# A change to a kernel

A Trainium2 kernel in Tile. Each change is traced through the code before it is run; then its result is given, and at the end why.

## The inputs

From the reference program:

~~~python
D_MODEL = 2048
BATCH = 1
SEQ = 256
DEPTH = 4
N_MIXERS = 3
EPS = 1e-6
BLOCK = 128
NEG_INF = -1e30
N_BUCKETS = 32
MAX_DISTANCE = 128
N_BIAS_HEADS = 32
MEM_LEN = 256
MEM_HEADS = 4
MEM_HEAD_DIM = 256
MEM_WIDTH = MEM_HEADS * MEM_HEAD_DIM
SELF_WIDTH = D_MODEL
BRANCH_WIDTH = SELF_WIDTH + MEM_WIDTH
A_HEADS = 16
A_Q_LORA = 1536
A_KV_LORA = 512
A_NOPE = 128
A_ROPE = 64
A_V = 128
ROPE_THETA = 10000.0
A_IN = A_Q_LORA + A_KV_LORA + A_ROPE + MEM_WIDTH + BRANCH_WIDTH
B_HEADS = N_BIAS_HEADS
B_KV_HEADS = 4
B_HEAD_DIM = 64
IDX_HEADS = 16
IDX_DIM = 64
IDX_TOPK_MAX = 256
B_IN = (B_HEADS * B_HEAD_DIM + 2 * B_KV_HEADS * B_HEAD_DIM + IDX_HEADS * IDX_DIM
        + IDX_DIM + IDX_HEADS + MEM_WIDTH + BRANCH_WIDTH)
C_HEADS = N_BIAS_HEADS
C_KV_HEADS = 4
C_HEAD_DIM = 64
WINDOW = 128
C_IN = C_HEADS * C_HEAD_DIM + 2 * C_KV_HEADS * C_HEAD_DIM + MEM_WIDTH + BRANCH_WIDTH
N_A = (DEPTH + 2) // 3
N_B = (DEPTH + 1) // 3
N_C = DEPTH // 3
_drawn_inputs = setup_inputs
def setup_inputs(seed: int = 0) -> dict:
    key = jax.random.key(seed)
    ks = jax.random.split(key, 16)
    nrm = jax.random.normal
    f32 = jnp.float32
    return {
        "x": nrm(ks[0], (BATCH, SEQ, D_MODEL), f32),
        "mem": nrm(ks[1], (BATCH, MEM_LEN, D_MODEL), f32),
        "norm_in": 1.0 + 0.02 * nrm(ks[2], (DEPTH, D_MODEL), f32),
        "final_norm": 1.0 + 0.02 * nrm(ks[3], (D_MODEL,), f32),
        "mem_norm": 1.0 + 0.02 * nrm(ks[4], (D_MODEL,), f32),
        "rel_bias": 0.2 * nrm(ks[5], (N_BUCKETS, N_BIAS_HEADS), f32),
        "w_in_a": nrm(ks[6], (N_A, D_MODEL, A_IN), f32) * D_MODEL ** -0.5,
        "a_q_norm": 1.0 + 0.02 * nrm(ks[7], (N_A, A_Q_LORA), f32),
        "w_uq": nrm(ks[8], (N_A, A_Q_LORA, A_HEADS * (A_NOPE + A_ROPE)), f32) * A_Q_LORA ** -0.5,
        "a_kv_norm": 1.0 + 0.02 * nrm(ks[9], (N_A, A_KV_LORA), f32),
        "w_ukv": nrm(ks[10], (N_A, A_KV_LORA, A_HEADS * (A_NOPE + A_V)), f32) * A_KV_LORA ** -0.5,
        "w_in_b": nrm(ks[11], (N_B, D_MODEL, B_IN), f32) * D_MODEL ** -0.5,
        "w_in_c": nrm(ks[12], (N_C, D_MODEL, C_IN), f32) * D_MODEL ** -0.5,
        "c_sinks": nrm(ks[13], (N_C, C_HEADS), f32),
        "w_mem_kv": nrm(ks[14], (DEPTH, D_MODEL, 2 * MEM_WIDTH), f32) * D_MODEL ** -0.5,
        "w_out": nrm(ks[15], (DEPTH, BRANCH_WIDTH, D_MODEL), f32) * BRANCH_WIDTH ** -0.5,
    }
def setup_inputs(seed=0):
    import zlib
    import numpy as np
    out = dict(_drawn_inputs(seed))
    spreads = {}
    factors = {'norm_in': 3.601,
     'final_norm': 2.943,
     'mem_norm': 8.0,
     'a_q_norm': 8.0,
     'a_kv_norm': 8.0,
     'c_sinks': 5.247}
    for name, (base, spread) in spreads.items():
        noise = np.random.default_rng([zlib.crc32(name.encode()), seed]).standard_normal(out[name].shape)
        drawn = base * np.exp(spread * noise) if base else spread * noise
        out[name] = __import__('jax').numpy.asarray(drawn.astype(out[name].dtype))
    for name, factor in factors.items():
        out[name] = (out[name] * factor).astype(out[name].dtype)
    return out
~~~

## The kernel

This version passes the check below. Parts that the changes do not touch are left out, as marked.

~~~python
import math
from contextlib import ExitStack
import concourse.bass as bass
import concourse.tile as tile
from concourse import mybir
from concourse._compat import with_exitstack
F32 = mybir.dt.float32
F32R = mybir.dt.float32r
I32 = mybir.dt.int32
AF = mybir.ActivationFunctionType
OP = mybir.AluOpType
AX = mybir.AxisListType
P = 128
S = 256
D = 2048
EPS = 1e-6
NEG = -1e30
TAKEN = -3e38
BIG = 3e38
A_QL, A_KVL, A_ROPE, A_NOPE = 1536, 512, 64, 128
MEMW = 1024
ST = 2
N_TAB = 384
# ... lines 24 to 29 stand in the diff
    nc = tc.nc
    depth = len(kinds)
    cst = ctx.enter_context(tc.tile_pool(name="cst", bufs=1))
    wp = ctx.enter_context(tc.tile_pool(name="wp", bufs=1))
    act = ctx.enter_context(tc.tile_pool(name="act", bufs=1))
    wk = ctx.enter_context(tc.tile_pool(name="wk", bufs=1))
    ps = ctx.enter_context(tc.tile_pool(name="ps", bufs=1, space=bass.MemoryType.PSUM))
    dr = ctx.enter_context(tc.tile_pool(name="dr", bufs=1, space=bass.MemoryType.DRAM))
    def misc(name, dt=F32):
        return ps.tile([P, 512], dt, name=name, tag="mp", bufs=4)
    def tmp(name, n=512, dt=F32):
        return wk.tile([P, n], dt, name=name, tag=f"t{n}", bufs=3)
    def small(name, n, dt=F32, bufs=None):
        return wk.tile([P, n], dt, name=name, tag=f"s{n}" if bufs is None else name,
                       bufs=bufs or 6)
    def f32(ap):
        return ap.bitcast(F32)
    def copy_act(o, i, scale=1.0):
        return nc.scalar.activation(o, i, AF.Copy, scale=scale)
    def split(hi, lo, src):
        copy_act(hi, src)
        nc.vector.tensor_sub(lo, src, f32(hi))
    behind = []
    waiting = []
    def split_in_order(hi, lo, src):
        with ExitStack() as held:
            for ins in behind:
                held.enter_context(tc.issue_after(ins))
            one = copy_act(hi, src)
            two = nc.vector.tensor_sub(lo, src, f32(hi))
        behind[:] = [one.ins, two.ins]
    x = cst.tile([P, 2, D], F32, name="x")
    ident = cst.tile([P, P], F32, name="ident")
    gvec = cst.tile([P, P], F32, name="gvec")
    mT = [act.tile([P, 2, 4, S], F32R, name="mT", tag=f"big{c}") for c in range(4)]
    raw_in = {}
# ... lines 66 to 72 left out
    def scaled(q, gcol, raw, k0=0, k1=4, pin=False):
        for k in range(k0, k1):
            g = gvec[:, gcol + k:gcol + k + 1]
            one = copy_act(q[:, 0, k, :], raw[:, k, :], scale=g)
            if pin:
                tc.keep_in_program_order(one)
# ... lines 79 to 81 left out
    features_in("mem", "xT", 4, a["c_memT"], 0, 0, 1)
    ones = cst.tile([P, P], F32, name="ones")
    nc.vector.memset(ones, 1.0)
    idle = misc("idle")
# ... lines 86 to 95 left out
    def x_rows(c):
        cs = slice(c * 1024, (c + 1) * 1024)
        tc.keep_in_program_order(nc.gpsimd.dma_start(
            x[:, :, cs], a["x"].rearrange("b (t p) d -> p t (b d)", p=P)[:, :, cs]))
# ... lines 100 to 112 left out
    def bias_tables():
        oh = wk.tile([32, N_TAB], F32, name="oh", tag="t512", bufs=3)
        tc.keep_in_program_order(nc.gpsimd.dma_start(oh, a["c_onehot"]))
        rb = wk.tile([32, 32], F32, name="rb", tag="rb", bufs=1)
        tc.keep_in_program_order(nc.gpsimd.dma_start(rb, a["rel_bias"]))
        pt = misc("pt")
        nc.tensor.matmul(pt[:32, :N_TAB], rb, oh, start=True, stop=True)
        room = act.tile([P, 2, 4, S], F32, name="tb", tag="y", bufs=1)
        for v in range(2):
            mk = wk.tile([32, N_TAB], F32, name=f"mk{v}", tag="t512", bufs=3)
# ... lines 123 to 130 left out
    def rsqrt_mean(dst, ssq, n):
        m = ssq.shape[-1]
        v = small("rv", m)
        nc.vector.tensor_scalar(v, ssq, 1.0 / n, EPS, op0=OP.mult, op1=OP.add)
# ... lines 135 to 137 left out
        nc.vector.tensor_scalar(i1, i0, -1.0, float(0x5F3759DF), op0=OP.mult, op1=OP.add)
        y = i1.bitcast(F32)
        for it in range(3):
# ... lines 141 to 145 left out
            nc.vector.scalar_tensor_tensor(y2, w, 1.5, y, op0=OP.add, op1=OP.mult)
            y = y2
    def spread(dst, cols):
        pr = misc("spr")
        for t in range(2):
            dg = wk.tile([P, S], F32, name="dg", tag="e", bufs=4)[:, :P]
# ... lines 152 to 157 left out
    def stage(w, k0, m, cols, feed=None):
        n = cols[1] if len(cols) == 2 else cols[1] * cols[4]
        wr = wp.tile([P, ST * 512], F32, name="wr", tag="wr", bufs=WR)
        src = w[k0 * P:(k0 + m) * P, :].rearrange("(k p) n -> p k n", p=P)
        dst = wr[:, :m * n].rearrange("p (k n) -> p k n", k=m)
        if feed is not None:
            for k in range(m):
                feed(k0 + k, 1)
                tc.keep_in_program_order(
                    nc.sync.dma_start(dst[:, k, :], src[:, k, cols[0]:cols[0] + n]))
        elif len(cols) == 2:
            nc.sync.dma_start(dst, src[:, :, cols[0]:cols[0] + n])
        else:
            c0, r, step, off, width = cols
            for k in range(m):
                nc.sync.dma_start(dst[:, k, :].rearrange("p (r c) -> p r c", r=r),
                                  src[:, k, c0:c0 + r * step].rearrange("p (r c) -> p r c", r=r)
                                  [:, :, off:off + width])
        return wr, n
    def parts_of(wr, n, piece=None, ahead=None):
        wh = wp.tile([P, ST * 512], F32R, name="wh", tag="wh", bufs=3)
        wl = wp.tile([P, ST * 512], F32R, name="wl", tag="wl", bufs=3)
        for c in range(0, n, piece or n):
            at = slice(c, c + (piece or n))
            if ahead is not None:
                ahead(c // piece)
            split_in_order(wh[:, at], wl[:, at], wr[:, at])
        return wh, wl
    def accumulators(name):
        return ps.tile([P, 2, 512], F32, name=f"acc_{name}", tag="acc", bufs=2)
    def rows_of_two(y, w, k0, staged):
        accs = [accumulators("wo") for c in range(2)]
        for s in range(0, 4, ST):
# ... lines 191 to 193 left out
            for c in range(2):
                wr, n = staged.pop(0) if staged else stage(w, k0 + s, ST, (c * 512, 512))
                wh, wl = parts_of(wr, ST * n)
# ... lines 197 to 208 left out
    def rows_step(acc, xt, s, kts, wh, wl, n, late=None):
# ... lines 210 to 231 left out
    def first_two(nm, w, one, two, late=None):
        accs = [accumulators(name) for name, c0, n in (one, two)]
        halves = accs[1][:].rearrange("p j (v s) -> p j v s", v=2)
        def piece(which, s, m=ST):
            name, c0, n = which
            wr, n = stage(w, s, m, (c0, n))
            return parts_of(wr, m * n)
        for c in range(4):
            s = 4 * c
            a0 = piece(one, s)
            nm.place(c)
            a1 = piece(one, s + ST)
            if late is not None:
                for v in range(2):
                    tc.keep_in_program_order(copy_act(late[:, s:s + 4, v * 64:v * 64 + 64],
# ... lines 247 to 249 left out
            if two[2] == 512:
                b0, b1 = piece(two, s), piece(two, s + ST)
                rows_step(accs[1], nm.at, s, 16, *b0, 512, late)
                rows_step(accs[1], nm.at, s + ST, 16, *b1, 512, late)
            else:
                columns_step([halves[:, j] for j in range(2)], nm.at, s, 16, *piece(two, s, 2 * ST))
        return accs[0], accs[1] if two[2] == 512 else halves
    def rows_by(xt, kts, w, k0, cols, name, hooks={}, opening=None, between={}, late=None):
        acc = accumulators(name)
        n = cols[1] if len(cols) == 2 else cols[1] * cols[4]
        step = 4 if n <= 256 else ST
        for s in range(0, kts, step):
            if opening and s >= 4:
                opening(s, step)
            wr, n = stage(w, k0 + s, step, cols, opening if opening and s < 4 else None)
            if opening:
                hooks[s][0]()
            wh, wl = parts_of(wr, step * n, n if opening and s < 8 else None,
                              hooks[s][1] if opening and s < 4 else None)
            with ExitStack() as held:
                for f in between.get(s, ()):
                    ins = f()
                    if ins is not None:
                        held.enter_context(tc.issue_after(ins))
                for k in range(step):
                    q = xt[(s + k) // 4]
                    at = slice(k * n, (k + 1) * n)
                    if late is not None:
                        late_rows(acc, late, s + k, kts, wh[:, at], wl[:, at], n)
                    for t in range(0 if late is None else 1, 2):
                        xh, xl = (q[:, v, (s + k) % 4, t * P:(t + 1) * P] for v in range(2))
                        first, last = s + k == 0, s + k == kts - 1
                        nc.tensor.matmul(acc[:, t, :n], xh, wh[:, at], start=first, stop=False)
                        nc.tensor.matmul(acc[:, t, :n], xh, wl[:, at], start=False, stop=False)
                        nc.tensor.matmul(acc[:, t, :n], xl, wh[:, at], start=False, stop=last)
            for f in () if opening else hooks.get(s, ()):
                f()
        return acc
    def columns_by(xt, kts, w, k0, cols, name, hooks={}, apart=False):
        if apart:
            acc = [misc(f"acc_{name}")[:].rearrange("p (v s) -> p v s", v=2) for j in range(2)]
        else:
            whole = accumulators(name)[:].rearrange("p j (v s) -> p j v s", v=2)
            acc = [whole[:, j] for j in range(2)]
        step = 2 * ST
        for s in range(0, kts, step):
            wr, n = stage(w, k0 + s, step, cols)
            wh, wl = parts_of(wr, step * n)
# ... lines 298 to 310 left out
    def total(acc):
        z = wk.tile([P, 2, S], F32, name="z", tag="z", bufs=2)
        copy_act(z, acc[:, :, 1, :])
        nc.vector.tensor_add(z, z, acc[:, :, 0, :])
        return z
    def head_parts(dst, acc):
        z = wk.tile([P, 2, S], F32, name="zl", tag="z", bufs=2)
        if isinstance(acc, list):
            at = [(dst[:, :, j], z[:, j], acc[j]) for j in range(2)]
            for d, zj, q in at:
                one = copy_act(d[:, 0], q[:, 0, :])
            for d, zj, q in at:
                nc.vector.tensor_sub(zj, q[:, 0, :], f32(d)[:, 0])
                two = nc.vector.tensor_add(d[:, 1], zj, q[:, 1, :])
            return one.ins, two.ins
        one = copy_act(dst[:, 0], acc[:, :, 0, :])
        nc.vector.tensor_sub(z, acc[:, :, 0, :], f32(dst)[:, 0])
        two = nc.vector.tensor_add(dst[:, 1], z, acc[:, :, 1, :])
        return one.ins, two.ins
    class Norm:
# ... lines 331 to 334 left out
        def chunk(self, c):
            if self.layer == 0:
                self.room()
                scaled(self.at[-1], 64 + c * 4, raw_in["x", c, "at"], pin=True)
            else:
                T = act.tile([P, 2, 512], F32, name="xt", tag="aux", bufs=AUX)
            for t in range(2):
                src = x[:, t, c * 512:(c + 1) * 512]
                if self.layer:
                    turned(T[:, t], src, 4)
                one = square_sum(self.ss[:, t * 4 + c:t * 4 + c + 1], src)
                if self.layer == 0:
                    tc.keep_in_program_order(one)
            if self.layer:
                raw = raw_tile("xR")[:]
                fetched(raw.rearrange("p (t w) -> p t w", t=8), stored(T), 4, nc.sync.dma_start)
                self.raw.append(raw.rearrange("p (t m b) -> p t m b", m=4, b=32))
        def room(self):
            self.at.append(act.tile([P, 2, 4, S], F32R, name="xT", tag="xT", bufs=4))
        def place(self, c):
# ... lines 355 to 357 left out
            for k in range(4):
                g = gvec[:, 64 + self.layer * 16 + c * 4 + k:65 + self.layer * 16 + c * 4 + k]
                hi, lo = (self.at[c][:, v, k].rearrange("p (t b) -> p t b", b=32) for v in range(2))
                one = tc.keep_in_program_order(copy_act(hi, self.raw[c][:, :, k], scale=g))
                two = nc.vector.scalar_tensor_tensor(lo, self.raw[c][:, :, k], g, f32(hi),
                                                     op0=OP.mult, op1=OP.subtract)
            behind.extend((one.ins, two.ins))
        def finish(self):
            s2 = small("xs2", 2)
            nc.vector.tensor_reduce(s2, self.ss.rearrange("p (t c) -> p t c", t=2), AX.X, OP.add)
# ... lines 368 to 373 left out
            self.half = wk.tile([P, S], F32, name="half", tag="half", bufs=1)
# ... lines 375 to 378 left out
    mv = [[dr.tile([P, 2, 2, 512], F32R, name=f"mv{i}{p}") for p in range(2)] for i in range(depth)]
    def memory():
# ... lines 381 to 384 left out
        def rows_in(c):
            q = act.tile([P, 2, 512], F32, name="mrow", tag="pq", bufs=PQ)
            mrow.append(q)
            tc.keep_in_program_order(nc.sync.dma_start(
                q, a["mem"].rearrange("b (t p) d -> p t (b d)", p=P)[:, :, c * 512:(c + 1) * 512]))
        def squares(c):
            for t in range(2):
                square_sum(mss[:, t * 4 + c:t * 4 + c + 1], mrow[c][:, t, :])
        def scales():
            s2 = small("ms2", 2)
            nc.vector.tensor_reduce(s2, mss.rearrange("p (t c) -> p t c", t=2), AX.X, OP.add)
            rsqrt_mean(mrstd, s2, D)
            nc.vector.tensor_scalar(m16, mrstd, 0.0625, None, op0=OP.mult)
        def loaded(c, k0, k1):
            features_in("mem", "xT", 4, a["c_memT"], c, k0, k1)
        def first(s):
            c, k = s // 4, s % 4
            if s == 14:
                rows_in(0)
            if s >= 4:
                scaled(mT[c], 4 * c, raw_in["mem", c, "at"], k, k + 2)
        def early(k):
            scaled(mT[0], 0, raw_in["mem", 0, "at"], k, k + 1)
        def second(s):
            if s < 6:
                rows_in(1 + s // 2)
            if 4 <= s < 10:
                squares((s - 4) // 2)
            if s == 12:
                squares(3)
                scales()
                values(0, 0, held.pop())
        def values(i, p_, acc):
            v = [act.tile([P, 2, 512], F32R, name="mv", tag="aux", bufs=AUX) for z in range(2)]
            for t in range(2):
                sc = mrstd[:, t:t + 1]
                copy_act(v[0][:, t, :], acc[:, t], scale=sc)
                nc.vector.scalar_tensor_tensor(v[1][:, t, :], acc[:, t], sc, f32(v[0])[:, t, :],
# ... lines 423 to 451 stand in the diff
                        f()
                acc = rows_by(mT, 16, w, 0, (p_ * 512, 512), "mk",
                              {k: [lambda k=k: second(k)] for k in range(0, 14, 2)} if start else {6: [job]})
                T = act.tile([P, 2, 512], F32, name="mkT", tag="pq", bufs=PQ)
                for t in range(2):
                    rows_ = wk.tile([P, 512], F32, name="mkz", tag="z", bufs=2)
                    copy_act(rows_, acc[:, t], scale=m16[:, t:t + 1])
                    turned(T[:, t], rows_, 4)
                d = mk[i][p_]
                for b in range(4):
                    nc.gpsimd.dma_start(
                        bass.AP(tensor=d.tensor, offset=d.offset + b * P,
                                ap=[[1024, 32], [512, 2], [32 * 1024, 4], [1, P]]),
                        T[b * 32:(b + 1) * 32].rearrange("q t (j e) -> q t j e", j=4))
                if start:
                    late_constants()
                job()
        assert not jobs
    def turned(T, rows_, n):
        return nc.vector.transpose(T.rearrange("p (j m b) -> p m j b", j=n, b=32),
                            rows_.rearrange("p (m j b) -> p m j b", j=n, b=32))
    def stored(T):
        size = T.shape[2]
        d = dr.tile([2, P, size], F32, name="placed", tag=f"placed{size}", bufs=4)
        nc.gpsimd.dma_start(d.rearrange("t p w -> p t w"), T)
        return d, size
    def placed(raw, T, n):
        fetched(raw, stored(T), n, nc.gpsimd.dma_start)
    def fetched(raw, at, n, start):
        d, size = at
        w = size // n
        for j in range(4):
            start(raw[j * 32:(j + 1) * 32],
                  bass.AP(tensor=d.tensor, offset=d.offset + (j % n) * w,
                          ap=[[size, 32], [32 * size, 8], [1, w]]))
    def in_order(*args):
# ... lines 488 to 490 left out
    def raw_tile(name):
        return act.tile([P, 1024], F32, name=name, tag="pq", bufs=PQ)
    def transposed(dst, srcs, n=P, late=False):
        for i0 in range(0, len(srcs), 4):
            i1 = min(len(srcs), i0 + 4)
            tp = misc("tr", F32R)
            for i in range(i0, i1):
                nc.tensor.transpose(tp[:, (i - i0) * n:(i - i0 + 1) * n], srcs[i], identr[:n, :n])
            copy_act(dst(i0, i1), f32(tp)[:, :(i1 - i0) * n].rearrange("p (j c) -> p j c", c=n)[:, :, 64 * late:])
    def gate(nm, w, c0, hooks):
        gT = None
        for h in range(2):
            z = total(columns_by(nm.at, 16, w, 0, (c0 + h * S, S), "g", hooks[h]))
# ... lines 504 to 508 left out
            nc.vector.scalar_tensor_tensor(th, th, 1.0, z, op0=OP.add, op1=OP.mult)
        return gT
    def gate_by_rows(nm, w, c0, hooks={}, between={}):
        acc = rows_by(nm.at, 16, w, 0, (c0, 512), "gr", hooks, None, between)
        gT = act.tile([P, 8, 4, 32], F32, name="gTr", tag="gT", bufs=1)
        d = dr.tile([2, P, 512], F32, name="turned", tag="turned", bufs=4)
        for t in range(2):
            z = wk.tile([P, 512], F32, name="zg", tag="z", bufs=2)
            copy_act(z, acc[:, t], scale=nm.col("halves", t))
            th = tmp("th")
            nc.scalar.activation(th, z, AF.Tanh)
            nc.vector.scalar_tensor_tensor(th, th, 1.0, z, op0=OP.add, op1=OP.mult)
# ... lines 521 to 528 left out
    def gated(y, o, gT, j):
        yt = wk.tile([P, 512], F32, name="yt", tag="yt", bufs=1)
# ... lines 531 to 537 left out
        split(y[:, 0, j:j + 2, :], y[:, 1, j:j + 2, :], y3)
    def paired(y, o, gT, j):
        def by_rows(q):
            return q.rearrange("p n (t b) -> p t n b", b=32)
        yt = wk.tile([P, 512], F32, name="yt", tag="yt", bufs=1)[:].rearrange("p (t n b) -> p t n b", n=2, b=32)
        nc.vector.tensor_mul(yt, o.rearrange("p (t n b) -> p t n b", n=2, b=32), gT[:, :, j:j + 2, :])
        split(by_rows(y[:, 0, j:j + 2, :]), by_rows(y[:, 1, j:j + 2, :]), yt)
    def normalized(e, r, n):
        copy_act(e[:, :n], e[:, :n], scale=r)
    class Turn:
        def __init__(self, n, planes, raw=None, room=None):
# ... lines 549 to 552 left out
            if room is None:
                room = wk.tile([P, 768], F32, name="T", tag="T", bufs=3)
            self.T = room[:, :self.size].rearrange("p (m j n b) -> p m j n b", m=m, j=4, n=n)
        def add(self, s, es):
            for t, e in enumerate(es):
                at = [i for i, (k, u) in enumerate(self.planes) if u == t]
                step = at[1] - at[0] if len(at) > 1 else 1
                nc.vector.transpose(self.T[:, at[0]:at[-1] + 1:step, :, s, :], e[:, :len(at) * P].rearrange(
                    "p (m j b) -> p m j b", m=len(at), j=4))
        def send(self):
# ... lines 563 to 565 left out
            if self.raw is None:
                self.raw = wk.tile([P, 768], F32R, name="pL", tag="pL", bufs=3)
# ... lines 568 to 573 left out
        def parts(self):
            n = 512
            pH = wk.tile([P, 768], F32R, name="pH", tag="T", bufs=3)[:, :n]
            tc.keep_in_program_order(copy_act(pH, f32(self.raw)[:, :n]))
            nc.vector.tensor_sub(self.raw[:, :n], f32(self.raw)[:, :n], f32(pH))
            return pH, self.raw
    class Sums:
        def __init__(self, turns, sums, whole=False):
            self.turns, self.sums, self.whole = turns, sums, whole
        def steps(self, y, gT, hold=False):
# ... lines 584 to 586 left out
            def summed(z):
                last, finish = self.sums(z, y, gT, p_s[z])
                if hold and z == 1:
                    waiting.append(finish)
                else:
                    finish()
                return last
            return [lambda: parts(0), lambda: summed(0), lambda: parts(1), lambda: summed(1)]
    def masked_softmax(score, bias, scale=None, nsk=None):
        es = []
        mn, sm = small("mn", 2), small("sm", 2)
        for b in range(2):
            n = (b + 1) * P
            sp = score(b)
            e = u = wk.tile([P, S], F32, name="u", tag="e", bufs=4)
# ... lines 602 to 605 left out
            nc.vector.tensor_tensor_reduce(u[:, :n], sp[:, :n], bi, -1.0,
                                           nsk if nsk is not None else BIG,
                                           op0=OP.add, op1=OP.min, accum_out=mn[:, b:b + 1])
# ... lines 609 to 616 left out
            es.append(e)
# ... lines 618 to 631 left out
    def memory_loads(i, part):
        raw = act.tile([P, 1024], F32R, name="mkr", tag="pq", bufs=PQ)
        v = [act.tile([P, 2, 512], F32R, name="mvr", tag="aux", bufs=AUX) for z in range(2)]
        (nc.gpsimd.dma_start if part else in_order)(f32(raw[:]), mk[i][part])
        for h in range(2):
            if part:
                nc.gpsimd.dma_start(v[h], mv[i][part][:, h])
            else:
                in_order(f32(v[h][:]), f32(mv[i][part][:, h]))
        return raw, v
    def memory_project(nm, i, w, mq0, g0, part, steps, deferred, loaded=None, begun=None):
        qT, kT = [], []
        raw, v = loaded or memory_loads(i, part)
        def keys():
            hi = act.tile([P, 1024], F32R, name="mkh", tag="pq", bufs=PQ)
            tc.keep_in_program_order(copy_act(hi, f32(raw)))
            nc.vector.tensor_sub(raw, f32(raw), f32(hi))
            kT.extend(z.rearrange("p (t m b) -> p t m b", m=4, b=32) for z in (hi[:], raw[:]))
        for h in range(2):
            if part == 0:
                hooks = ({}, {4: [] if begun is not None else steps[:1]})[h]
            elif deferred:
# ... lines 654 to 658 left out
            acc = begun if h == 0 and begun is not None else columns_by(
                nm.at, 16, w, 0, (mq0 + part * 512 + h * 256, 256), "mq", hooks)
            q = act.tile([P, 2, 2, S], F32R, name="mqT", tag="pq", bufs=PQ)
            head_parts(q, acc)
            qT.append(q)
        if begun is not None:
            hooks = {4: steps}, {}
        elif deferred:
# ... lines 667 to 670 left out
    def memory_attend(nm, kT, v, qT):
        ws = []
        for h in range(2):
# ... lines 674 to 676 left out
            for b in range(2):
                sp = misc("msp")
# ... lines 679 to 681 left out
                for n_, (l, r_) in enumerate(seq):
# ... lines 683 to 686 left out
                e = wk.tile([P, S], F32, name="e", tag="e", bufs=4)
                nc.scalar.activation(e, sp[:, :S], AF.Exp, bias=ms[:, :1], scale=nm.col("rstd", b),
                                     accum_out=sm[:, b:b + 1])
                es.append(e)
# ... lines 691 to 694 left out
            turn.add(0, es)
            ws.append(turn.send())
        def sums(h, y, gT, p_s):
            pH, pL = p_s
            o = misc("mo")
            for j in range(2):
                c = (2 * h + j) * P
                seq = [(v[z][:, t, c:c + P], p_[:, t * S:(t + 1) * S])
                       for t in range(2) for z, p_ in ((0, pH), (0, pL), (1, pH))]
                for n_, (l, r_) in enumerate(seq):
                    one = nc.tensor.matmul(o[:, j * S:(j + 1) * S], l, r_, start=n_ == 0, stop=n_ == 5)
            return one.ins, lambda: gated(y, o, gT, 2 * h)
        return Sums([ws[:1], ws[1:]], lambda h, y, gT, p_s: sums(h, y, gT, p_s[0]))
    def rope(dst, src, t, n):
        cb = cos[:, t, None, :].to_broadcast([P, n, A_ROPE])
        q = A_ROPE // 2
        rot = wk.tile([P, 4, A_ROPE], F32, name="rot", tag="rot", bufs=1)[:, :n]
# ... lines 712 to 715 left out
    class Latent:
        def __init__(self, nm, i, j):
# ... lines 718 to 720 left out
            self.g0 = self.mq0 + MEMW
        def first(self):
# ... lines 723 to 727 left out
            def q_rows(c, acc):
                T = act.tile([P, 2, 512], F32, name="cqT", tag="pq", bufs=PQ)
                gots.append(raw_tile("cqR")[:].rearrange("p (t m b) -> p t m b", m=4, b=32))
                for t in range(2):
                    rows_ = wk.tile([P, 512], F32, name="cqz", tag="z", bufs=2)
                    copy_act(rows_, acc[:, t])
                    square_sum(ss[:, t * 3 + c:t * 3 + c + 1], rows_)
                    turned(T[:, t], rows_, 4)
                placed(gots[c].rearrange("p t m b -> p t (m b)"), T, 4)
            def kv_parts():
                for k in range(4):
                    g = gvec[:, 56 + j * 4 + k:57 + j * 4 + k]
                    hi, lo = (self.cT[3][:, v, k].rearrange("p (t b) -> p t b", b=32) for v in range(2))
                    tc.keep_in_program_order(copy_act(hi, raw[:, :, k], scale=g))
                    nc.vector.scalar_tensor_tensor(lo, raw[:, :, k], g, f32(hi), op0=OP.mult, op1=OP.subtract)
                tc.keep_in_program_order(copy_act(self.kr[:, 0], kraw))
                nc.vector.tensor_sub(self.kr[:, 1], kraw, f32(self.kr)[:, 0])
            def q_parts(c):
                for k in range(4):
                    g = gvec[:, 32 + j * 12 + 4 * c + k:33 + j * 12 + 4 * c + k]
                    hi, lo = (self.cT[c][:, v, k].rearrange("p (t b) -> p t b", b=32) for v in range(2))
                    tc.keep_in_program_order(copy_act(hi, gots[c][:, :, k], scale=g))
                    nc.vector.scalar_tensor_tensor(lo, gots[c][:, :, k], g, f32(hi), op0=OP.mult, op1=OP.subtract)
            for c, acc in enumerate(first_two(nm, w, ("cq", 0, 512), ("cq", 512, 512))):
                q_rows(c, acc)
            acc1 = rows_by(nm.at, 16, w, 0, (A_QL, 288), "kva")
            rows_ = act.tile([P, 2, 512], F32, name="ckv", tag="aux", bufs=AUX)
            for t in range(2):
                copy_act(rows_[:, t, :288], acc1[:, t, :288], scale=nm.col("rstd", t))
            acc2 = rows_by(nm.at, 16, w, 0, (A_QL + 288, 288), "kvb")
            ks = small("kss", 2, bufs=2)
            self.kr = act.tile([P, 2, S], F32R, name="kr", tag="kr", bufs=1)
            T = wk.tile([P, 2, A_ROPE], F32, name="krT", tag="krT", bufs=1)
            for t in range(2):
                copy_act(rows_[:, t, 288:], acc2[:, t, :224], scale=nm.col("rstd", t))
                square_sum(ks[:, t:t + 1], rows_[:, t, :])
                raw = wk.tile([P, S], F32, name="krw", tag="e", bufs=4)
                copy_act(raw[:, :A_ROPE], acc2[:, t, 224:288], scale=nm.col("rstd", t))
                kr = wk.tile([P, 1, A_ROPE], F32, name="krr", tag="krr", bufs=1)
                rope(kr, raw[:, None, :A_ROPE], t, 1)
                turned(T[:, t], kr[:, 0], 2)
            kraw = wk.tile([P, S], F32, name="kraw", tag="krh", bufs=1)
# ... lines 770 to 772 left out
            T = act.tile([P, 2, 512], F32, name="ckT", tag="pq", bufs=PQ)
            raw = raw_tile("ckR")[:].rearrange("p (t m b) -> p t m b", m=4, b=32)
            for t in range(2):
                copy_act(rows_[:, t, :], rows_[:, t, :], scale=kvr[:, t:t + 1])
                turned(T[:, t], rows_[:, t, :], 4)
            placed(raw.rearrange("p t m b -> p t (m b)"), T, 4)
            q_rows(2, rows_by(nm.at, 16, w, 0, (1024, 512), "cq",
# ... lines 780 to 782 left out
            nc.vector.tensor_reduce(s0, ss.rearrange("p (t c) -> p t c", t=2), AX.X, OP.add)
# ... lines 784 to 794 left out
        def project(self, g, steps):
# ... lines 796 to 801 left out
            if g % 2 == 0:
                acc = rows_by(self.cT[:3], 12, wq, 0, (g * 768, 8, 192, A_NOPE, A_ROPE), "qr", begin)
                begin = {}
                self.rotaries = []
                rows_ = act.tile([P, 2, 512], F32, name="qrz", tag="pq", bufs=PQ)
                for t in range(2):
                    copy_act(rows_[:, t], acc[:, t])
                for z in range(2):
                    T = tmp("qrT")[:].rearrange("p (t w) -> p t w", t=2)
                    for t in range(2):
                        rr = wk.tile([P, 4, A_ROPE], F32, name="qrr", tag="e", bufs=4)
                        rope(rr, rows_[:, t, z * S:(z + 1) * S].rearrange("p (h d) -> p h d", h=4), t, 4)
                        turned(T[:, t], rr.rearrange("p h d -> p (h d)"), 2)
                    self.rotaries.append(stored(T))
            raw = raw_tile("qrR")
            fetched(raw[:].rearrange("p (t w) -> p t w", t=8), self.rotaries.pop(0), 2, nc.gpsimd.dma_start)
            for half in range(2):
                acc = columns_by(self.cT[:3], 12, wq, 0, (g * 768 + half * 384, 2, 192, 0, A_NOPE), "qn",
                                 {} if half else begin)
                q = act.tile([P, 2, 2, S], F32R, name="qn", tag="pq", bufs=PQ)
                ahead = head_parts(q, acc)
                qn.append(q)
            def rotary():
                r4 = raw[:].rearrange("p (t m b) -> p m t b", m=4, b=32)
                with ExitStack() as held:
                    for ins in ahead + begun:
                        held.enter_context(tc.issue_after(ins))
                    tc.keep_in_program_order(copy_act(quads(qr), r4))
                    nc.vector.tensor_sub(quads(qr)[64:], r4[64:], quads(f32(qr))[64:])
            for half in range(2):
                acc = columns_by(self.cT[3:], 4, wkv, 0, (g * 1024 + half * 512, 2, 256, 0, A_NOPE), "kn",
                                 apart=half == 1)
                k = act.tile([P, 2, 2, S], F32R, name="kn", tag="pq", bufs=PQ)
                begun = head_parts(k, acc)
                kn.append(k)
            acc = rows_by(self.cT[3:], 4, wkv, 0, (g * 1024, 4, 256, A_NOPE, A_NOPE), "va",
                          {2: [rotary]})
            split(v[0][:, 0], v[0][:, 1], acc[:, 0])
            copy_act(v[1][:, 0], acc[:, 1])
            return (qn, qr, kn, v), lambda: gate_by_rows(self.nm, self.w, self.g0 + g * 512)
        def attend(self, qn, qr, kn, v):
            ws = []
            for h in range(4):
                def score(b):
                    sp = misc("sp")
# ... lines 847 to 855 left out
                    for n_, (l, r_) in enumerate(seq):
# ... lines 857 to 859 left out
                if h % 2 == 0:
                    ws.append(Turn(2, CAUSAL))
                ws[-1].add(h % 2, masked_softmax(score, lambda b, n, u: caus[:, S - n:], self.scale))
                if h % 2 == 1:
                    ws[-1].send()
            def sums(z, y, gT, p_s):
                o = misc("o")
                pp = [p_.rearrange("p (t n b) -> p t n b", n=2, b=32) for p_ in p_s[0]]
                for s in range(2):
                    c = (2 * z + s) * P
                    for n_, (u, p_) in enumerate(((0, 0), (0, 1), (1, 0))):
                        nc.tensor.matmul(o[:, s * S:(s + 1) * S], v[0][:, u, c:c + P], pp[p_][:, :8, s, :],
# ... lines 872 to 875 left out
            return Sums([ws[:1], ws[1:]], sums)
    class Grouped:
        def __init__(self, nm, i, sparse):
# ... lines 879 to 882 left out
            self.g0 = self.mq0 + MEMW
        def first(self):
            nm, w = self.nm, self.w
            self.late = act.tile([P, 16, P], F32R, name="xL", tag="y", bufs=1) if self.sparse else None
            acc, self.begun = first_two(nm, w, ("kv", self.kv0, 512),
# ... lines 888 to 898 left out
            for t in range(2):
                copy_act(kv[:, t].rearrange("p a s -> p (a s)"), acc[:, t], scale=nm.col("rstd", t))
                turned(T[:, t], kv[:, t, 0, :], 2)
            placed(raw[:].rearrange("p (t w) -> p t w", t=8), T, 2)
            def keys():
                r4 = raw[:].rearrange("p (t m b) -> p m t b", m=4, b=32)
                tc.keep_in_program_order(copy_act(quads(self.k[:, :, 0]), r4))
# ... lines 906 to 910 left out
        def dup(self, dst, rows_, n):
            s3 = rows_.rearrange("p (g d) -> p g d", g=n)[:, :, None, :].to_broadcast([P, n, 2, 64])
            hl = act.tile([P, 4, 2, 2, 64], F32R, name="hl", tag="pq", bufs=PQ)[:, :n]
            split(hl[:, :, 0], hl[:, :, 1], s3)
            transposed(dst, [hl[:, g, v].rearrange("p a b -> p (a b)") for g in range(n) for v in range(2)])
        def stacked(self, dst, src, sc, n, late=False):
            m = src.shape[0]
            s3 = src.rearrange("p (g d) -> p g d", g=n)
            hl = act.tile([P, 8, 2, 64], F32R, name="hl", tag="pq", bufs=PQ)[:m, :n]
            copy_act(hl[:, :, 0, :], s3, scale=sc)
# ... lines 921 to 923 left out
        def select(self):
# ... lines 925 to 932 left out
            copy_act(r2[:64], nm.col("rstd", 0)[64:])
            h0 = 0
            for n in (8, 4, 4):
                cols = n * 64 + (80 if h0 == 12 else 0)
                acc = self.begun if h0 == 0 else rows_by(
                    nm.at, 16, w, 0, (2560 + h0 * 64, cols), "iq",
                    late=self.late if h0 == 8 else None)
                for t in range(2):
                    sc = nm.col("rstd", t)
                    to = lambda i0, i1: iqT[h0 // 8][t][:, h0 % 8 + i0:h0 % 8 + i1]
                    if t == 0 and h0 < 12:
                        z = tmp("late")[:64, :n * 64]
                        copy_act(z, acc[64:, 0, :n * 64])
                        nc.vector.tensor_add(z, z, acc[:64, 0, :n * 64])
                        self.stacked(to, z, r2[:64], n)
                        continue
                    self.stacked(to, acc[:, t, :n * 64], sc, n, t == 0)
                    sl = slice(t * P, (t + 1) * P)
                    if h0 == 12:
                        ik = tmp("ik")[:, :80]
                        copy_act(ik, acc[:, t, 256:336], scale=sc)
# ... lines 954 to 958 left out
            copy_act(iw2[:64], even)
            copy_act(iw2[64:], odd)
            self.keys()
            room = act.tile([P, 4, S], F32, name="sco", tag="gT", bufs=1)
            for b in range(2):
# ... lines 964 to 966 left out
                for h in range(16 if b else 8):
                    sp = misc("isp")
# ... lines 969 to 972 left out
                    rl = wk.tile([P, S], F32, name="rl", tag="e", bufs=4)
# ... lines 974 to 977 left out
                    else:
                        nc.vector.scalar_tensor_tensor(sco[1 - cur][:, :n], rl[:, :n], c,
                                                       sco[cur][:, :n], op0=OP.mult, op1=OP.add)
                        cur = 1 - cur
                rows_ = slice(0, P) if b else slice(64, P)
                if b == 0:
                    copy_act(sco[1 - cur][64:, :n], sco[cur][:64, :n])
                    nc.vector.tensor_add(sco[cur][64:, :n], sco[cur][64:, :n], sco[1 - cur][64:, :n])
                    nc.vector.memset(self.sel[:64, 0, :n], 0.0)
                nc.vector.tensor_add(sco[1 - cur][rows_, :n], sco[cur][rows_, :n], caus[rows_, S - n:])
                cur = 1 - cur
                for it in range(8):
                    m8 = small("m8", 8)[rows_]
                    nc.vector.max(m8, sco[cur][rows_, :n])
                    nc.vector.match_replace(sco[1 - cur][rows_, :n], m8, sco[cur][rows_, :n], TAKEN)
                    cur = 1 - cur
                nc.vector.tensor_scalar(self.sel[rows_, b, :n], sco[cur][rows_, :n], -2e38, NEG,
                                        op0=OP.is_gt, op1=OP.mult)
        def project(self, g, steps):
            nm, ahead = self.nm, []
            acc = rows_by(nm.at, 16, self.w, 0, (g * 512, 512), "q", {8: steps[:1], 10: steps[1:2]})
            T = [tmp("qT")[:].rearrange("p (t w) -> p t w", t=2) for z in range(2)]
            for t in range(2):
                rows_ = wk.tile([P, 512], F32, name="qz", tag="z", bufs=2)
                begun = [copy_act(rows_, acc[:, t], scale=nm.col("eighth", t)).ins]
                for z in range(2):
                    begun.append(turned(T[z][:, t], rows_[:, z * S:(z + 1) * S], 2).ins)
                ahead.extend(begun)
# ... lines 1006 to 1011 left out
            q = [act.tile([P, 4, S], F32R, name="qS", tag="pq", bufs=PQ) for z in range(2)]
            def parts_q(z):
                r4 = raw[z][:].rearrange("p (t m b) -> p m t b", m=4, b=32)
                one = tc.keep_in_program_order(copy_act(quads(q[z]), r4))
                two = nc.vector.tensor_sub(quads(q[z])[64:], r4[64:], quads(f32(q[z]))[64:])
                if z == 0:
                    behind.extend((one.ins, two.ins))
# ... lines 1019 to 1021 left out
            pairs, sums = self.attend(g, q)
            hooks = {2: [lambda: behind.extend(ahead)],
                     14: [fetch, lambda: parts_q(0), pairs[0], lambda: parts_q(1)] + pairs[1:]}
            if g < 3:
                for s_, half in ((4, 0), (14, 1)):
                    hooks.setdefault(s_, []).append(lambda half=half: self.load_biases(g + 1, half))
            return sums, gate_by_rows(nm, self.w, self.g0 + g * 512, hooks, {14: steps[2:]})
        def load_biases(self, g, half):
# ... lines 1030 to 1034 left out
            self.biases[g].append(bm)
        def attend(self, g, q):
            ws = []
            def one(n_, h):
                def score(b):
                    sp = misc("sp")
# ... lines 1041 to 1055 left out
                if n_ % 2 == 0:
                    ws.append(Turn(2, CAUSAL, self.raw[n_ // 4] if n_ % 4 == 2 else None,
                                   None if n_ else self.first_turn))
                ws[-1].add(n_ % 2, masked_softmax(score, bias, None, nsk))
                if n_ % 2 == 1:
                    ws[-1].send()
            def sums(z, y, gT, p_s):
                o = misc("o")
                for t in range(2):
                    for u in (1, 0):
                        one = nc.tensor.matmul(o[64 * u:64 * u + 64, t * S:], self.v[:, t, g * 64:g * 64 + 64],
                                               p_s[u][:, 512 * t:512 + 256 * t], start=t == 0, stop=t == 1)
                return one.ins, lambda: paired(y, o, gT, 2 * z)
            order = (0, 2, 1, 3, 4, 6, 5, 7)
            def pair(m):
                for n_ in (2 * m, 2 * m + 1):
                    one(n_, order[n_])
            return [lambda m=m: pair(m) for m in range(4)], lambda: Sums([ws[:2], ws[2:]], sums, True)
    def last_out(w, part, y):
# ... lines 1075 to 1083 left out
        def add(c0, n, k, t, acc, weigh=True):
            cs = slice(c0, c0 + n)
            xs = x[:, t, cs]
            nc.vector.tensor_add(xs, xs, acc)
            square_sum(f5[:, t * 5 + k:t * 5 + k + 1], xs)
            if weigh:
                nc.vector.tensor_mul(xg[t][:, cs], xs, fg[:, cs])
# ... lines 1091 to 1095 left out
        def most(t, n):
            ss = small("fss", 1)
            nc.vector.tensor_reduce(ss, f5[:, t * 5:t * 5 + n], AX.X, OP.add)
            sv = small("fsv", 1)
            nc.vector.tensor_scalar(sv, ss, 1.0 / D, EPS, op0=OP.mult, op1=OP.add)
            return sv
        def plus(t, sv, n):
            v = small("fv", 1)
            tc.keep_in_program_order(nc.vector.scalar_tensor_tensor(
                v, f5[:, t * 5 + n:t * 5 + n + 1], 1.0 / D, sv, op0=OP.mult, op1=OP.add))
            return v
        def norm_out(t, v):
# ... lines 1108 to 1116 left out
            nc.vector.scalar_tensor_tensor(fr, w_, 1.5, r, op0=OP.add, op1=OP.mult)
            for e, (c0, c1) in enumerate(((0, 256), (896, 1216), (256, 896), (1216, 1792), (1792, 2048))):
# ... lines 1119 to 1134 left out
        for c in range(2, 4):
            acc = accumulators("wo0")[:, 0]
            for s in range(0, 4, ST):
                wr, n = stage(w, part * 4 + s, ST, (c * 512, 512))
                q = act.tile([P, 2, 4, S], F32R, name="wk", tag="xT", bufs=4)[:].rearrange(
                    "p v k c -> p v (k c)")
# ... lines 1141 to 1148 left out
        acc = accumulators("wo1")
        for e, (c, c0, n) in enumerate(((2, 0, 512), (3, 0, 256), (3, 256, 256))):
# ... lines 1151 to 1159 left out
    nm = Norm(0)
    memory()
    for i in range(depth):
        kind = kinds[i]
# ... lines 1164 to 1171 left out
        def w_out(part, y, last, chunks=range(4), between={}):
            accs = rows_of_two(y, a["w_out"][i], part * 4, staged) if not last and 0 in chunks else []
            for c in chunks:
                acc = accs[c] if c < len(accs) else rows_by(
                    [y], 4, a["w_out"][i], part * 4, (c * 512, 512), "wo", {}, None, between)
                xs = x[:, :, c * 512:(c + 1) * 512]
# ... lines 1178 to 1181 left out
        for part in (4, 0, 1, 2, 3, 5):
            if part >= 4:
# ... lines 1184 to 1187 left out
                sums = memory_attend(*at)
                gT = gating()
            elif kind:
                sums, gT = mixer.project(part, steps)
                sums = sums()
            else:
                at, gating = mixer.project(part, steps)
                sums = mixer.attend(*at)
# ... lines 1196 to 1253 left out
def kernel(**inputs):
# ... lines 1255 to 1261 left out
    for name, v in [(n, inputs[n]) for n in _INS] + list(_constants().items()) + list(_features_first(inputs).items()):
        v = _np.ascontiguousarray(v)
        arrays[f"in_{name}_dram"] = v
        args[name] = nc.dram_tensor(f"in_{name}_dram", v.shape, _mybir.dt.from_np(v.dtype),
                                    kind="ExternalInput").ap()
# ... lines 1267 to 1271 left out
~~~

## The check

Each version is built for the chip and then run in the instruction-level simulator with its race detector on. The run must end, and the outputs must be finite and agree with the reference within bounds. A version can fail by a data race, a semaphore race, a deadlock, NaN or inf, wrong values, a read of memory that it has not written, or a refusal by the build. The simulator fills memory that was never written with NaN and refuses most reads of bytes that still belong to an earlier tile. Tile gives a tile its slot at its first write; tiles of one tag take their slots in the order in which the code first writes them, while other ready work may be reordered; a deadlock over slots is found when the kernel is built. The race detector takes semaphore waits and drains, with what follows from them, as order. Queue order serves between TensorE's matmuls and transposes, except in the row-tile case below; on another engine it does not order a compute instruction's write after an earlier compute instruction's read, whatever the distance. It also counts as data races, when nothing orders them, two engines on one PSUM bank and 32-partition quadrant, reads included; two matmuls from different row tiles of one tiling mode into one bank and quadrant; and two Pool instructions in which different Q7 cores both read or both write the same 16 partitions, the cores being counted from each operand's start partition. A wait on an engine's compute instruction covers its earlier compute instructions. Most reads of SBUF or PSUM bytes last written under another tensor's name are refused, padding included.

## Change 1, to the kernel above

~~~diff
--- before.py
+++ after.py
@@ -24,6 +24,7 @@
 PQ, AUX, WR = 5, 4, 5
 IDLE = 9
 CAUSAL = [(0, 0), (0, 1), (1, 1)]
+BLOCKS = "SSPSPSPS"
 @with_exitstack
 def kernel_body(ctx: ExitStack, tc: tile.TileContext, a: dict, out: bass.AP,
                              kinds=(0, 1, 2, 0)):
@@ -423,29 +424,109 @@
                                                op0=OP.mult, op1=OP.subtract)
             for z in range(2):
                 nc.gpsimd.dma_start(mv[i][p_][:, z], v[z])
+        sT = []
+        def row_sums(c):
+            a_ = act.tile([P, 1024], F32, name="rowsA", tag="pq", bufs=PQ)[:].rearrange(
+                "p (g e t b) -> p g e t b", g=2, e=2, t=2)
+            z = act.tile([P, 1024], F32, name="rowsS", tag="pq", bufs=PQ)
+            nc.vector.tensor_add(a_.rearrange("p g e t b -> p (g e t b)"),
+                                 f32(mT[c])[:, 0].rearrange("p k s -> p (k s)"),
+                                 f32(mT[c])[:, 1].rearrange("p k s -> p (k s)"))
+            a11, a12, a21, a22 = (a_[:, :, e, t] for t in range(2) for e in range(2))
+            s_ = z[:].rearrange("p (n g b) -> p n g b", n=4, g=2)
+            nc.vector.tensor_add(s_[:, 0], a21, a22)
+            nc.vector.tensor_sub(s_[:, 1], s_[:, 0], a11)
+            nc.vector.tensor_sub(s_[:, 2], a11, a21)
+            nc.vector.tensor_sub(s_[:, 3], a12, s_[:, 1])
+            q = act.tile([P, 2, 1024], F32R, name="sT", tag="xT", bufs=4)
+            split(q[:, 0], q[:, 1], z)
+            sT.append(q[:].rearrange("p v (n g b) -> p v n g b", n=4, g=2))
+        def seven(i, w, c0):
+            two = [accumulators("st") for z in range(2)]
+            four = [misc("st") for z in range(4)]
+            bank = {"1": two[0][:, 0], "6": two[0][:, 1], "7": two[1][:, 0], "5": two[1][:, 1],
+                    "3": four[0], "4": four[1], "2": four[2], "p": four[3]}
+            left = {b: sum({"S": 0 if b == "p" else 3, "P": 6 if b in "234p" else 0}[k] for k in BLOCKS)
+                    for b in bank}
+            begun = set()
+            def product(b, xs, ws):
+                for u, v in ((0, 0), (0, 1), (1, 0)):
+                    left[b] -= 1
+                    nc.tensor.matmul(bank[b], xs[u], ws[v], start=b not in begun, stop=left[b] == 0)
+                    begun.add(b)
+            for g, kind in enumerate(BLOCKS):
+                wr = [stage(w, 2 * g + e, 1, (c0, 1024))[0] for e in range(2)]
+                rows_ = [[[mT[g // 2][:, v, 2 * (g % 2) + e, t * P:(t + 1) * P] for v in range(2)]
+                          for e in range(2)] for t in range(2)]
+                if kind == "P":
+                    for e in range(2):
+                        z = parts_of(wr[e], 1024)
+                        for n in range(2):
+                            for t in range(2):
+                                product(("23", "4p")[t][n],
+                                        rows_[t][e], [q[:, n * 512:(n + 1) * 512] for q in z])
+                    continue
+                sums = [[sT[g // 2][:, v, n, g % 2] for v in range(2)] for n in range(4)]
+                b11, b12, b21, b22 = (wr[e][:, n * 512:(n + 1) * 512] for e in range(2) for n in range(2))
+                one = [wk.tile([P, 768], F32R, name="wd", tag=tag, bufs=3)[:, :512] for tag in ("T", "pL")]
+                split_in_order(*one, b11)
+                d1 = act.tile([P, 1024], F32, name="w13", tag="pq", bufs=PQ)
+                d2 = act.tile([P, 1024], F32, name="w24", tag="pq", bufs=PQ)
+                nc.vector.tensor_sub(d1[:, :512], b12, b11)
+                nc.vector.tensor_sub(d2[:, :512], b22, d1[:, :512])
+                low = parts_of(wr[1], 1024)
+                nc.vector.tensor_sub(d2[:, 512:], b21, d2[:, :512])
+                nc.vector.tensor_sub(d1[:, 512:], b22, b12)
+                product("1", rows_[0][0], one)
+                product("2", rows_[0][1], [q[:, :512] for q in low])
+                product("3", sums[3], [q[:, 512:] for q in low])
+                z = parts_of(d2, 1024)
+                product("6", sums[1], [q[:, :512] for q in z])
+                product("4", rows_[1][1], [q[:, 512:] for q in z])
+                y_ = act.tile([P, 2, 1024], F32R, name="wy", tag="y", bufs=1)
+                z = [y_[:, v] for v in range(2)]
+                split_in_order(*z, d1)
+                product("5", sums[0], [q[:, :512] for q in z])
+                product("7", sums[2], [q[:, 512:] for q in z])
+            c_ = [act.tile([P, 2, 512], F32, name="u", tag="pq", bufs=PQ) for z in range(2)]
+            copy_act(c_[0][:, 0], bank["1"])
+            nc.vector.tensor_add(c_[0][:, 1], c_[0][:, 0], bank["6"])
+            nc.vector.tensor_add(c_[0][:, 0], c_[0][:, 0], bank["2"])
+            nc.vector.tensor_add(c_[1][:, 0], c_[0][:, 1], bank["5"])
+            nc.vector.tensor_add(c_[1][:, 1], c_[0][:, 1], bank["7"])
+            nc.vector.tensor_add(c_[0][:, 1], c_[1][:, 1], bank["4"])
+            nc.vector.tensor_add(c_[1][:, 1], c_[1][:, 1], bank["5"])
+            nc.vector.tensor_add(c_[1][:, 0], c_[1][:, 0], bank["3"])
+            nc.vector.tensor_add(c_[1][:, 1], c_[1][:, 1], bank["p"])
+            for p_ in range(2):
+                values(i, p_, c_[p_])
         def x_features(c):
             features_in("x", "y", 1, a["c_xT"], c, 0, 4)
             features_in("x", "y", 1, a["c_xT"], c + 1, 0, 4)
         held = []
         jobs = [[] for _ in range(15)]
         for at, job in ((0, bias_tables), (0, lambda: x_rows(0)),
-                        (1, lambda: x_rows(1)), (2, lambda: x_features(0)), (3, lambda: nm.chunk(0)),
-                        (5, lambda: nm.chunk(1)), (6, lambda: x_features(2)), (9, lambda: nm.chunk(2)),
-                        (11, lambda: nm.chunk(3)), (12, nm.finish)):
+                        (1, lambda: x_rows(1)), (0, lambda: row_sums(0)), (0, lambda: row_sums(1)),
+                        (1, lambda: row_sums(2)), (1, lambda: row_sums(3)),
+                        (10, lambda: x_features(0)), (11, lambda: nm.chunk(0)), (11, lambda: nm.chunk(1)),
+                        (12, lambda: x_features(2)), (13, lambda: nm.chunk(2)), (13, lambda: nm.chunk(3)),
+                        (14, nm.finish)):
             jobs[at].append(job)
         for n_, at in enumerate((3, 5, 7, 8, 10, 11, 12, 13)):
             jobs[at].append(lambda n_=n_: table_copies(n_ // 4, n_ % 4))
         for i in range(depth):
             w = a["w_mem_kv"][i]
+            if i:
+                seven(i, w, MEMW)
             for p_ in range(2):
                 start = i == p_ == 0
-                acc = rows_by(mT, 16, w, 0, (MEMW + p_ * 512, 512), "mv",
+                acc = None if i else rows_by(mT, 16, w, 0, (MEMW + p_ * 512, 512), "mv",
                               {s: [lambda s=s: first(s), lambda k, s=s: early(s + k)]
                                for s in range(0, 16, 2)} if start else {},
                               (lambda k, n: loaded(k // 4, k % 4, k % 4 + n) if k else None) if start else None)
                 if start:
                     held.append(acc)
-                else:
+                elif i == 0:
                     values(i, p_, acc)
                 def job():
                     for f in jobs.pop(0):
~~~

### Trace

1. Diff, hunk by hunk.
   - `BLOCKS = "SSPSPSPS"`: a new constant with five S and three P.
   - `row_sums(c)`: two `pq` tiles, and one `sT` tile in tag `xT` (bufs 4), filled from `mT[c]`.
   - `seven(i, w, c0)`: two `acc` tiles (4 banks) and four `mp` tiles (4 banks); SBUF tags `wr`, `wh`, `wl`, `T`, `pL`, `pq`, `aux` (through `values`), and `y` (bufs 1) for `wy`.
   - Job table: `row_sums` in jobs 0 and 1; `x_features(0)` moves 2→10, `chunk(0)` and `chunk(1)` 3/5→11, `x_features(2)` 6→12, `chunk(2)` and `chunk(3)` 9/11→13, `finish` 12→14.
   - Loop: `if i: seven(i, w, MEMW)`; the `mv` product by `rows_by` stays only for i = 0.

2. Does the algebra hold? `a_[:, :, e, t] for t ... for e` gives a11 (t0,e0), a12 (t0,e1), a21 (t1,e0), a22 (t1,e1). The sums are S1=a21+a22, S2=S1−a11, S3=a11−a21, S4=a12−S2. On the weights, d1 = [b12−b11 | b22−b12] and d2 = [b22−T1 | b21−T2].
   The products are 1=A11·B11, 2=A12·B21, 3=S4·B22, 4=A22·(B21−T2), 5=S1·T1, 6=S2·T2, 7=S3·T3. The tail forms c_[0][:,0]=P1+P2, c_[0][:,1]=P1+P6+P7+P4, c_[1][:,0]=P1+P6+P5+P3, c_[1][:,1]=P1+P6+P7+P5 (+p). These are C11, C21, C12 and C22 of the seven-product scheme with the sign of P4 flipped to suit its operand.
   Kind P adds t0n0→"2", t0n1→"3", t1n0→"4", t1n1→"p". Each of those banks reaches only its own output block. The values hold.

3. Do `start` and `stop` fall rightly? Bank "1" has left = 5·3 = 15, and each S trip takes 3. Bank "2" has 15 + 3·6 = 33, and each P trip takes 3 for each of two e. Bank "p" has 18, first touched at g=2. Each bank starts once and its counter reaches 0 on its last matmul. Each output is [128, 512] fp32, one full 2 KiB bank, so one group's start clears no other group's bits; the Trainium skill's PSUM page limits that clear to the output's bank and quadrants. This closes.

4. Are operands legal? Each `tensor_add` in the tail has one PSUM input and one SBUF input. The Trainium skill's PSUM page says a VectorE instruction may take at most one tensor input from PSUM, and that is kept. Matmul operands are F32R slices of 128 and 512 columns. `stage(w, 2*g+e, 1, (c0, 1024))` fills `wr[:, :1024]`, exactly ST·512. PSUM is 4 + 4 = 8 banks. No tag grows: `wy` and `sT` are 8 KiB like the existing `y` and `xT` tiles, and `w13` and `w24` are 4 KiB like `pq`.

5. Which job runs where? `start` pops once, at the end of (0,0): job 0. Every later (i,p_) pops twice, at hook s=6 and at its end. So (0,1) takes 1 and 2; `seven(1)`; (1,0) takes 3, 4; (1,1) takes 5, 6; `seven(2)`; (2,0) takes 7, 8; (2,1) takes 9, 10; `seven(3)`; (3,0) takes 11, 12; (3,1) takes 13, 14. That is 1 + 7·2 = 15, agreeing with `range(15)` and `assert not jobs`.

6. Are the sums written before their reads? `row_sums(0..3)` run in jobs 0 and 1, before `seven(1)`. `mT` is complete after (0,0)'s `first` hooks. The four `sT` tiles take all four `xT` slots once the raw memory chunks have been read by `scaled`. Closed for the reads; the slots' later life is taken in the next steps.

7. When are the `sT` slots free? `seven(1)`, `seven(2)` and `seven(3)` each read `sums = [[sT[g // 2][:, v, n, g % 2] ...` for every S block: g = 0 and 1 read sT[0], 3 reads sT[1], 5 reads sT[2], 7 reads sT[3]. So every `xT` slot stays held into `seven(3)`. `chunk(0)` at job 11 calls `self.room()`, which takes `act.tile(... tag="xT", bufs=4)`, and `scaled(self.at[-1], ...)` is its first write. In code order that is after `seven(3)`, which looks sound taken alone.

8. When is the `y` slot free? There is one. Writers in code order: `tb` (job 0), `wy` of `seven(1)` and `seven(2)` five times each, then `features_in("x", "y", 1, a["c_xT"], c, 0, 4)` for chunks 0 and 1 at job 10, then `wy` of `seven(3)`, g=0. The body of `features_in` is left out, but the call names the tag and its one buffer, and `chunk` reads the result as `raw_in["x", c, "at"]`.
   Question: is the raw x tile released before `seven(3)` needs `wy`? Its readers are the `scaled` calls of `chunk(0)` and `chunk(1)`, at job 11, in the hook of (3,0). Those come after `seven(3)`.

9. Does anything let those readers run early? By dataflow Tile could hoist `scaled` ahead of `seven(3)`, apart from the pin, but its destination is a new `xT` tile. All four `xT` slots are held by `sT`, and sT[0], the earliest to be freed, is still read in `seven(3)` by `product("5", sums[0], ...)` and `product("7", sums[2], ...)` at g=0 and g=1. Those products take `z = [y_[:, v] for v in range(2)]`, written by `split_in_order(*z, d1)` into `wy`.
   The chain is: `wy` waits for the raw x tile's release; that waits for `scaled` of `chunk(0)`; that waits for an `xT` slot; that waits for sT[0]'s last matmul; that waits for `wy`. The chain closes on itself.

10. Could order within a tag break it? `wy` cannot overtake: tiles of one tag are first written in code order, and job 10 precedes `seven(3)`. If the two x chunks are separate `y` tiles instead of halves of one, the first of them still holds the slot until `chunk(0)`. No other `xT` slot is free, since sT[1], sT[2] and sT[3] are read later still in `seven(3)`. The cycle stands under either layout.

11. Remaining places. `x_features(2)` at job 12 and `chunk(2)`, `chunk(3)` at job 13 have no `seven` between them, so no such cycle. In `seven(1)` and `seven(2)` no x tile holds `y`, since `x_features(0)` is only at job 10. The `acc` tiles of `seven` are read by its tail before the `mk` accumulator is asked for. `c_` takes two of the five `pq` slots, and `values` reads them into `aux`.

12. Weighing. Arithmetic, flags, operands and PSUM fit. The slot cycle between `y` and `xT` around `seven(3)` follows from the printed job indices and holds on every schedule. Slot deadlocks are found at build, before any value is computed, so the forecast is that the build reports a deadlock. The only unseen piece is how `features_in` carves its tile, and step 10 covers both ways.

Verdict before the run: it deadlocks (chance of passing: 4 in 100).

### Result

The version deadlocked.

~~~text
DeadlockException: Deadlock detected!
Tile wr_2427 (needed by I-2428, InstDMACopy from kernel.py::170) is waiting for a slot of tag 'wr' (without tag= or offset=, a tile's tag is its name) of pool 'wp' (bufs=5); all of that tag's slots are held by wr_2343, wr_2345, wr_2389, wr_2391, wr_2425.
Tile wy_2334 (needed by I-2335, InstActivation from kernel.py::49) is waiting for a slot of tag 'y' of pool 'act' (bufs=1); all of that tag's slots are held by raw_2287.
If the tiles on a line above must be live at the same time, raise bufs= for their tag or give some of them another tag.
  line 1349, in kernel: with _tile.TileContext(nc, schedule_with_timeline_sim=True) as tc:
~~~

## Trying a fix

Step 9 found this: `wy_2334` waits for the single `y` slot, held by `raw_2287`, the raw x tile of job 10. The `wr_2427` line, with all five `wr` slots held, is most likely the backlog behind it. The x fetch has to follow `seven(3)`.

~~~diff
--- before.py
+++ after.py
@@ -509,5 +509,5 @@
                         (1, lambda: x_rows(1)), (0, lambda: row_sums(0)), (0, lambda: row_sums(1)),
                         (1, lambda: row_sums(2)), (1, lambda: row_sums(3)),
-                        (10, lambda: x_features(0)), (11, lambda: nm.chunk(0)), (11, lambda: nm.chunk(1)),
+                        (11, lambda: x_features(0)), (11, lambda: nm.chunk(0)), (11, lambda: nm.chunk(1)),
                         (12, lambda: x_features(2)), (13, lambda: nm.chunk(2)), (13, lambda: nm.chunk(3)),
                         (14, nm.finish)):
~~~

Job 11 runs in the hook of (3,0), after `seven(3)`. There `y` and `xT` depend only on earlier products, and the list still puts `x_features(0)` before its two chunks. The count stays 15 jobs, and no tag grows. The remaining risk is a fault that the build never reached: an order in the left-out body of `features_in` or `finish`, or a race or numeric bound. That weighs less than the cycle now removed. Chance of passing: 84 in 100.

The patched version passed the check.

The run confirms that fetching the raw x tile after `seven(3)` breaks the cycle in the build, and no second fault shows in the simulator; the patched version was not run on a chip. The patch cures the fault for the check and keeps the whole seven-product scheme. It gives up having the first x fetch ahead of `seven(3)`: fetch and readers now share job 11. By the job list, moving `chunk(0)` and `chunk(1)` to job 12, still ahead of `x_features(2)`, would part them again. The fetch has to follow `seven(3)` only as long as `wy` and the raw tile share the one `y` slot. The patch leaves `wr` as it was and passes, so the `wr` line was backlog: `split_in_order` keeps each later split behind the split into `wy`, and the staged tiles wait to be read.

## Why change 1 failed

The rule that decides is that tiles of one tag are first written in code order, which the stated check gives. In a tag with one buffer, each tile's last reader must therefore be able to run without anything that waits for the next tile. Before the change, `seven` and its `wy` did not exist: `x_features(0)` stood at job 2 and its readers at jobs 3 and 5, with no printed `y` writer between them and no `sT` in the `xT` slots.

On a chip. The build stops while the instructions are being ordered, so no program exists and nothing reaches a chip.

The trace in hindsight. The forecast was right. Steps 8 and 9 decided it, with the job count of step 5, and the message confirms the pair in `y`. The `xT` leg of steps 7 and 9 agrees with the code but is not named by the message; step 9 sets the pin aside, and the cycle closes without it. Steps 8 and 10 rest on the left-out body of `features_in`; the result shows that one raw tile held `y`. The trace did not foresee the `wr` backlog, which is a consequence of the cycle. The patched version's pass also bears out steps 2 to 4 on values, flags and PSUM, for the simulator.

To carry over. When a change puts a new user into a tag or moves the readers of its tiles, list that tag's first writes in code order. Check that the readers of each tile can all run without anything that waits for the tile that takes its slot, with pins and the slots of the readers' targets included. A reader that stands later in the code than that next first write is a place to look, not by itself a deadlock.
